# A change to a kernel

A Trainium2 kernel in raw Bass. Each change is traced through the code before it is run; then its result is given, and at the end why.

## The inputs

From the reference program:

~~~python
D_MODEL = 1024
BATCH = 1
SEQ = 256
DEPTH = 1
DEC_BATCH = 8
DEC_SEQ = 1
PAST_LEN = 256
PAGE_SIZE = 128
HEAD_DIM = 64
NSA_HEADS = 8
NSA_KV_HEADS = 2
NSA_GROUP = NSA_HEADS // NSA_KV_HEADS
CMP_BLOCK = 32
CMP_STRIDE = 16
CMP_HIDDEN = 256
SEL_BLOCK = 64
N_SEL = 8
WINDOW = 512
NSA_Q_BLOCK = 64
MOBA_HEADS = 8
MOBA_BLOCK = 256
MOBA_TOPK = 3
MOBA_Q_BLOCK = 32
N_EXPERTS = 32
TOP_K = 4
D_FF = D_MODEL
SWIGLU_LIMIT = 7.0
SWIGLU_ALPHA = 1.702
MOE_BLOCK = 128
ROPE_THETA = 10000.0
EPS = 1e-6
NEG = -1e30
POS_BIG = 1e30
kernel_name = 'nsa_moba_gated_hybrid_moe_step'
~~~

The reference program's inputs, by name, type and shape:

~~~text
x_prompt: float32 [1, 256, 1024]
x_sample: float32 [8, 1, 1024]
cache_nsa_cmp_k: float32 [20, 128, 2, 64]
cache_nsa_cmp_v: float32 [20, 128, 2, 64]
cache_nsa_sel_k: float32 [20, 128, 2, 64]
cache_nsa_sel_v: float32 [20, 128, 2, 64]
cache_nsa_win_k: float32 [8, 256, 2, 64]
cache_nsa_win_v: float32 [8, 256, 2, 64]
cache_moba_k: float32 [20, 128, 8, 64]
cache_moba_v: float32 [20, 128, 8, 64]
page_table: int32 [8, 2]
norm_attn: float32 [1024]
w_in: float32 [1024, 4888]
g_qa: float32 [64]
g_ka: float32 [3, 64]
g_kc: float32 [64]
cmp_pos_k: float32 [32, 64]
cmp_w1_k: float32 [2048, 256]
cmp_w2_k: float32 [256, 64]
cmp_pos_v: float32 [32, 64]
cmp_w1_v: float32 [2048, 256]
cmp_w2_v: float32 [256, 64]
g_qb: float32 [64]
g_kb: float32 [64]
w_up_a: float32 [512, 1024]
w_up_b: float32 [512, 1024]
w_out: float32 [1024, 1024]
norm_ffn: float32 [1024]
w_router: float32 [1024, 32]
b_router: float32 [32]
w_gu: float32 [32, 1024, 2048]
b_gu: float32 [32, 2048]
w_down: float32 [32, 1024, 1024]
b_down: float32 [32, 1024]
~~~

## The kernel

This version passes the check below. Parts that the changes do not touch are left out, as marked.

~~~python
from contextlib import ExitStack
import numpy as np
import concourse.bass as bass
from concourse import mybir
F32 = mybir.dt.float32
I32 = mybir.dt.int32
BF16 = mybir.dt.bfloat16
U32 = mybir.dt.uint32
ALU = mybir.AluOpType
ACT = mybir.ActivationFunctionType
X = mybir.AxisListType.X
P = 128
D = 1024
KC = D // P
SEQ = 256
DB = 8
TOK = SEQ + DB
NT = 3
ROWS = [P, P, DB]
PAGE = 128
N_PAGES = 2
HD = 64
HALF = HD // 2
NSA_H, NSA_G, GRP = 8, 2, 4
MOBA_H = 8
KVA = NSA_G * HD
NC = 15
CST_R = 16
HID = 256
NEXP, TOPK = 32, 4
CAP = 64
ROUNDS = -(-TOK // CAP)
TWICE = 2
PASSES = NEXP + 1
EPS = 1e-6
BIG = 1e30
LIMIT, ALPHA = 7.0, 1.702
# ... lines 38 to 45 stand in the diff
    parts = {}
    parts["ident"] = np.eye(P)
    pos = np.zeros((P, NT))
    pos[:, 0], pos[:, 1], pos[:, 2] = p, p + P, SEQ
    half = HD // 2
    inv = (np.float32(10000.0) ** (-np.arange(half, dtype=np.float32) / np.float32(half))).astype(np.float32)
    ang = pos.astype(np.float32)[:, :, None] * inv
    cos, sin = np.cos(ang.astype(np.float32)), np.sin(ang.astype(np.float32))
# ... lines 54 to 91 left out
    at, cols = {}, 0
    for name, a in parts.items():
        n = int(np.prod(a.shape[1:]))
        at[name] = (cols, a.shape[1:])
        cols += n
    packed = np.concatenate([np.asarray(a, np.float32).reshape(P, -1) for a in parts.values()], 1)
    return at, np.ascontiguousarray(packed, dtype=np.float32)
def build(nc, t, const_at, const_w):
    ctx = ExitStack()
    with ctx:
        total = 53200
        arena = ctx.enter_context(nc.sbuf_tensor("arena", [P, total], F32))
        banks = ctx.enter_context(nc.psum_tensor("banks", [P, 8, 512], F32))
        def sem(name):
            return ctx.enter_context(nc.semaphore(name))
        dve_chain, chained = sem("dve_chain"), [0]
        def settle(ins):
            ins.then_inc(dve_chain, 1)
            chained[0] += 1
            nc.vector.wait_ge(dve_chain, chained[0])
        taken = [0]
        def at(offset, *dims):
            n = int(np.prod(dims))
            assert offset + n <= total, (offset, n)
            v = arena[:, offset:offset + n]
            if len(dims) == 1:
                return v
            names = "abcd"[:len(dims)]
            return v.rearrange(f"p ({' '.join(names)}) -> p {' '.join(names)}",
                               **{k: d for k, d in zip(names[1:], dims[1:])})
# ... lines 122 to 130 left out
        cst = take(const_w)
        moe_at = taken[0]
        xnT = take(KC, TOK)
        blk_at = region(2 * 1536 + 1536)
        v_sel, v_win = take(NT, KVA), take(NT, KVA)
        v_moba = take(NT, 512)
        g_nsa = take(NT, 24)
        qaT, qbT, kbT = take(4, TOK), take(4, TOK), take(4, TOK)
        ksT, kwT = take(TOK), take(TOK)
        kcT = take(NC + 120)
        small = take(64)
        out_at = region(2 * 4 * TOK)
        k_at = region(19 * P * 2)
        d_at = region(2 * 9 * 256 + 2 * 540)
        assert taken[0] <= total, taken[0]
        def const(name):
            c, shape = const_at[name]
# ... lines 148 to 151 left out
        ident, cos, sin = const("ident"), const("cos"), const("sin")
# ... lines 153 to 156 left out
        def rows_item(src, chunks, width):
            view = src.rearrange("(c p) n -> p c n", p=P)
# ... lines 159 to 166 left out
        ring_in = [sem(f"ring_in{s}") for s in range(RING)]
        ring_count = [0] * RING
        landed = {}
        def load_item(eng, n):
            s = n % RING
            if items[n] == "up_a":
                for g in range(NSA_G):
                    dst = ring[64 * g:64 * g + 64, s, :].rearrange("p (c n) -> p c n", c=4)
                    eng.dma_start(dst, up_a[g]).then_inc(ring_in[s], 16)
                ring_count[s] += 32
            else:
                dst, src = items[n](s)
                eng.dma_start(dst, src).then_inc(ring_in[s], 16)
                ring_count[s] += 16
            landed[n] = ring_count[s]
        def slot(n, chunks):
            width = SLOT // chunks
            return ring[:, n % RING, 0:chunks * width].rearrange("p (c n) -> p c n", c=chunks)
        def promise():
            count = [0] * RING
            for n, item in enumerate(items):
                count[n % RING] += 32 if item == "up_a" else 16
# ... lines 189 to 195 stand in the diff
            if group not in stored:
# ... lines 197 to 227 stand in the diff
                    act.wait_ge(mean_done, 1)
                    nc.scalar.activation(rstd, rstd, ACT.Sqrt).then_inc(root_done, 1)
                    for c in range(1, KC, 2):
                        act.wait_ge(turned, c + 1)
# ... lines 232 to 440 stand in the diff
        c_final, c_kept, c_zero, small_in, prompt_in = sem("c_final"), sem("c_kept"), sem("c_zero"), sem("small_in"), sem("prompt_in")
        rT = [at(k_at + 2432 * i, 19, P) for i in range(2)]
        hidden = [at(d_at + 4608 + 540 * i, 2, NSA_G, 9 * NC) for i in range(2)]
        w2 = [at(blk_at + 128 * i, 2, HD) for i in range(2)]
        pos_rows = [at(blk_at + 256 + P * i, P) for i in range(2)]
        pre, cube, bend = ([at(blk_at + 512 + 1080 * a + 270 * i, 270) for i in range(4)] for a in range(3))
        kc_rows = at(blk_at + 3752, 2, P)
        kc_sq, kc_ss = at(blk_at + 4008, 2 * P), at(blk_at + 4264, 4)
        vcZ, vc_rows = at(k_at + 4096, 4, P), at(k_at + 4608, 2, P)
        pieces = [(0, NC, 0), (1, 120, 9 - 8)]
        GELU_C = float(np.sqrt(2.0 / np.pi))
# ... lines 452 to 465 stand in the diff
            @block.tensor
            def _(pe):
                pe.wait_ge(small_in, 64)
                pe.wait_ge(prompt_in, 64)
                pe.wait_ge(cache_in, 16 * 64)
                for job in range(20):
                    if job >= 4:
                        pe.wait_ge(c_out[job % 2], job // 2 - 1)
                    if job < 2:
                        mm = nc.tensor.transpose(banks[:, job % 4, 0:CST_R], pos_rows[job][0:CST_R, :], ident[0:CST_R, 0:CST_R])
# ... lines 476 to 482 stand in the diff
                    pe.wait_ge(ring_in[(6 + i) % RING], landed[6 + i])
                    for e in range(2):
                        pe.wait_ge(c_out[e], [6, 10][i])
                    for m in range(2):
                        for r in range(CST_R):
                            first = CST_R * (r % 8) + r // 8
# ... lines 489 to 508 left out
            def copies(eng, copy, e):
                for job in range(e, 20, 2):
                    eng.wait_ge(c_turned, job + 1)
                    if job < 2:
                        eng.wait_ge(c_zero, 1)
                        pairs = rT[job][:, 18, :].rearrange("p (r c) -> p c r", c=CST_R)
                        copy(pairs[:, 0:2, :], banks[:, job % 4, 0:CST_R].rearrange("p (c r) -> p c r", r=8)).then_inc(c_out[e], 1)
                    else:
                        i, q = divmod(job - 2, 9)
                        pairs = rT[i][:, 2 * q:2 * q + 2, :].rearrange("p a (r c) -> p a c r", c=CST_R)
                        copy(pairs, banks[:, job % 4, 0:2 * P].rearrange("p (a c r) -> p a c r", a=NSA_G, r=8)).then_inc(c_out[e], 1)
# ... lines 520 to 535 left out
            def _(dve):
                copies(dve, nc.vector.tensor_copy, 1)
                for k in range(4):
                    dve.wait_ge(hid_done, k + 1)
                    bank = banks[:, 4 + k, :]
# ... lines 541 to 544 left out
                for k in range(4):
                    dve.wait_ge(h_chain, k + 1)
                    view = lambda a, g: a.rearrange("p (s g c) -> p s g c", s=9, g=NSA_G)[:, :, g, :]
# ... lines 548 to 556 left out
                sq = kc_sq.rearrange("p (a d) -> p a d", d=HD)
# ... lines 558 to 563 left out
                nc.vector.tensor_tensor(x, x, head_gain[:, 6, :].unsqueeze(1).broadcast_to([P, 4, HD]), ALU.mult).then_inc(c_normed, 1)
# ... lines 565 to 577 left out
        slot_in = [sem(f"cache_slot{i}") for i in range(3)]
        q_spread, k_turned, k_out, qk_done = sem("q_spread"), sem("k_turned"), [sem("k_out_act"), sem("k_out_dve")], sem("qk_done")
        gate_e, gate_done, gate_rows, d_min, d_exp = (sem("d_" + x) for x in ("ge", "gd", "gr", "min", "exp"))
        d_prob, d_turned, d_kept, pv_done, o_out, o_turned, o_kept = (sem("d_" + x) for x in ("prob", "turned", "kept", "pv", "oout", "oturned", "okept"))
        K_NAMES = ("cache_nsa_sel_k", "cache_nsa_win_k", "cache_moba_k")
        V_NAMES = ("cache_nsa_sel_v", "cache_nsa_win_v", "cache_moba_v")
# ... lines 584 to 592 stand in the diff
                        if q - 3 < DB:
                            sp.wait_ge(k_turned, 3 * (q - 3) + 3)
                        else:
                            sp.wait_ge(pv_done, q - 3 - DB + 1)
                    dst, arrived = cache[q % 3], slot_in[q % 3]
                    for g in range(N_PAGES):
                        page = sp.value_load(pages[0:1, 2 * b + g:2 * b + g + 1], min_val=0, max_val=t["cache_moba_k"].shape[0] - 1)
                        sp.dma_start(dst[:, P * g:P * g + P], t[names[0]][page].rearrange("p h d -> p (h d)")).then_inc(arrived, 16)
                        sp.dma_start(dst[:, 512 + 512 * g:1024 + 512 * g], t[names[2]][page].rearrange("p h d -> p (h d)")).then_inc(arrived, 16)
# ... lines 602 to 604 left out
            def _(pool):
                nc.gpsimd.memset(at(d_at, 1728), 0.0).then_inc(q_spread, 1)
                nc.gpsimd.memset(at(d_at + 2368, 808), 0.0).then_inc(q_spread, 1)
            @block.tensor
            def _(pe):
                def turn_keys(b):
                    pe.wait_ge(slot_in[b % 3], 80 * (b // 3 + 1))
                    for k in range(3):
                        job = 3 * b + k
# ... lines 614 to 940 left out
        g_done, g_sig, up_done, up_scaled, merged, out_done, out_added, x_in = (sem("m_" + x) for x in ("g", "sig", "up", "scaled", "merged", "out", "added", "x"))
# ... lines 942 to 956 left out
        bias = at(m_at, 3 * D)
        bias_parts = at(m_at + 3 * D, 3 * D // 2).bitcast(BF16)
        SPLIT = 3 * NEXP
        with nc.Block() as block:
# ... lines 961 to 1030 left out
            def _(dve):
# ... lines 1032 to 1046 left out
                for j in range(4):
                    nc.vector.tensor_copy(at(k_at, D)[0:DB, 256 * j:256 * j + 256], banks[32 * j:32 * j + DB, 4, 0:256]).then_inc(out_added, 1)
                dve.wait_ge(out_added, 8)
                nc.vector.tensor_tensor(h[0:DB, 2, :], h[0:DB, 2, :], at(k_at, D)[0:DB, :], ALU.add).then_inc(out_added, 1)
# ... lines 1051 to 1055 left out
            free[k] = (a + n, b)
            return at(a, *dims)
        def etake_bf16(rows, *dims):
            n = int(np.prod(dims))
            names = "abcd"[:len(dims)]
# ... lines 1061 to 1067 stand in the diff
        acc = etake(KC, TOK)
        TAIL = 64 + DB
        tail_rows = xn2[:, 2, :]
        w_router, b_router = etake(KC, NEXP), etake(NEXP)
        logits, top8, top_f, gate4 = etake(NT, NEXP), etake(NT, 8), etake(NT, 8), etake(NT, 8)
# ... lines 1073 to 1082 left out
        S = {n: sem("e_" + n) for n in names}
        r_in, r_done, r_exp, r_counted, r_max = (sem("r_" + x) for x in ("in", "done", "exp", "counted", "max"))
        r_cast, r_left, r_tail_left, r_copied = sem("r_cast"), sem("r_left"), sem("r_tail_left"), sem("r_copied")
# ... lines 1086 to 1101 left out
                        nc.tensor.matmul(banks[:, 1, NEXP * i:NEXP * i + NEXP], const("before") if k == i else ones, chosen[:, k, :], start=(k == 0), stop=(k == i))
# ... lines 1103 to 1177 left out
        BG, BU, BX, BT, BA, BY, BS = 0, 1, 2, 3, 4, 5, 6
# ... lines 1179 to 1383 left out
                nc.tensor.matmul(banks[:, 7, 0:1], const("before"), over[:, 1:2], start=True, stop=True).then_inc(l_found, 1)
                gate_up(pe, 0, 0, 0)
                pe.wait_ge(l_wanted, 2)
                nc.tensor.matmul(banks[:, 7, 1:2], const("before"), over[:, 3:4], start=True, stop=True)
# ... lines 1388 to 1602 left out
    for name, shape in _OUTPUTS:
# ... lines 1604 to 1607 left out
~~~

## The check

Each version is built for the chip and then run in the instruction-level simulator with its race detector on. The run must end, and the outputs must be finite and agree with the reference within bounds. A version can fail by a data race, a semaphore race, a deadlock, NaN or inf, wrong values, a read of memory that it has not written, or a refusal by the build. The simulator fills memory that was never written with NaN and refuses most reads of bytes that still belong to an earlier tile.

## Change 1, to the kernel above

~~~diff
--- before.py
+++ after.py
@@ -38,8 +38,8 @@
 QSCALE = -(HD ** -0.5)
 SLOT = 4096
 RING = 6
-BLOCK_AT = [0, 512, 1024, 1304, 1816, 2328]
-BLOCK_W = [512, 512, 280, 512, 512, 512]
+BLOCK_AT = [512, 1024, 0, 1304, 1816, 2328]
+BLOCK_W = [512, 280, 512, 512, 512, 512]
 GATES_AT = 2840
 def constants():
     p = np.arange(P)
@@ -189,7 +189,7 @@
                 landed[n] = count[n % RING]
             return count
         dense_count = promise()
-        const_in, rows_in, vec_in = sem("const_in"), sem("rows_in"), sem("vec_in")
+        const_in, vec_in = sem("const_in"), sem("vec_in")
         pages_in, ffn_gain_in = sem("pages_in"), sem("ffn_gain_in")
         stored, store_count = {}, {}
         def store(eng, dst, src, group):
@@ -197,31 +197,16 @@
                 stored[group], store_count[group] = sem(f"stored_{group}"), 0
             eng.dma_start(dst, src).then_inc(stored[group], 16)
             store_count[group] += 16
-        def norm_phase(tag, src, dst, gain, scratch, first):
-            sq_done, mean_done, root_done = sem(tag + "sq"), sem(tag + "mean"), sem(tag + "root")
-            scaled = sem(tag + "scaled")
-            turned, copied = sem(tag + "turned"), sem(tag + "copied")
+        def norm_phase(src, dst, gain, scratch):
+            sq_done, mean_done, root_done = sem("n2_sq"), sem("n2_mean"), sem("n2_root")
+            scaled, turned, copied = sem("n2_scaled"), sem("n2_turned"), sem("n2_copied")
             sumsq, rstd = small[:, 0:3], small[:, 4:7]
-            cleared = sem(tag + "cleared") if first else None
             with nc.Block() as block:
                 @block.sync
                 def _(sp):
-                    if not first:
-                        sp.dma_start(gain, t["norm_ffn"].partition_broadcast(P)).then_inc(ffn_gain_in, 16)
-                    if first:
-                        sp.wait_ge(cleared, 1)
-                        sp.dma_start(src[:, 0:2, :], t["x_prompt"].rearrange("a (t p) d -> p (a t) d", p=P)).then_inc(rows_in, 16)
-                        sp.dma_start(src[0:DB, 2, :], t["x_sample"].rearrange("a b d -> (a b) d")).then_inc(rows_in, 16)
-                        sp.dma_start(gain, t["norm_attn"].partition_broadcast(P)).then_inc(vec_in, 16)
-                        sp.dma_start(cst, t["const"]).then_inc(const_in, 16)
-                        for i, v in enumerate([t["g_qa"], t["g_ka"][0], t["g_ka"][1], t["g_ka"][2], t["g_qb"], t["g_kb"], t["g_kc"]]):
-                            sp.dma_start(head_gain[:, i, :], v.partition_broadcast(P)).then_inc(vec_in, 16)
-                        for n in range(RING):
-                            load_item(sp, n)
+                    sp.dma_start(gain, t["norm_ffn"].partition_broadcast(P)).then_inc(ffn_gain_in, 16)
                 @block.scalar
                 def _(act):
-                    if first:
-                        act.wait_ge(rows_in, 32)
                     for i in range(NT):
                         nc.scalar.activation(scratch, src[:, i, :], ACT.Square, accum_out=sumsq[:, i:i + 1]).then_inc(sq_done, 1)
                         act.wait_ge(sq_done, i + 1)
@@ -232,209 +217,328 @@
                         nc.scalar.copy(xnT[:, c, :], banks[:, c, 0:TOK]).then_inc(copied, 1)
                 @block.vector
                 def _(dve):
-                    if first:
-                        nc.vector.memset(src[:, 2, :], 0.0).then_inc(cleared, 1)
-                        dve.wait_ge(vec_in, 16 * 8)
-                    else:
-                        dve.wait_ge(ffn_gain_in, 16)
+                    dve.wait_ge(ffn_gain_in, 16)
                     dve.wait_ge(sq_done, NT)
                     nc.vector.tensor_scalar(rstd, sumsq, 1.0 / D, EPS, ALU.mult, ALU.add).then_inc(mean_done, 1)
                     dve.wait_ge(root_done, 1)
                     settle(nc.vector.reciprocal(rstd, rstd))
-                    if not first:
-                        settle(nc.vector.memset(dst[:, 2, :], 0.0))
+                    settle(nc.vector.memset(dst[:, 2, :], 0.0))
                     for i in range(NT):
-                        r = P if first else ROWS[i]
+                        r = ROWS[i]
                         nc.vector.scalar_tensor_tensor(dst[0:r, i, :], src[0:r, i, :], rstd[0:r, i:i + 1], gain[0:r, :], ALU.mult, ALU.mult).then_inc(scaled, 1)
-                    if first:
-                        for i in (0, 4):
-                            settle(nc.vector.tensor_scalar(head_gain[:, i, :], head_gain[:, i, :], QSCALE, None, ALU.mult))
                     for c in range(0, KC, 2):
                         dve.wait_ge(turned, c + 1)
                         nc.vector.tensor_copy(xnT[:, c, :], banks[:, c, 0:TOK]).then_inc(copied, 1)
                 @block.tensor
                 def _(pe):
-                    if first:
-                        pe.wait_ge(const_in, 16)
                     pe.wait_ge(scaled, NT)
                     for c in range(KC):
                         for i in range(NT):
                             r = ROWS[i]
                             mm = nc.tensor.transpose(banks[:, c, P * i:P * i + r], dst[0:r, i, P * c:P * c + P], ident[0:r, 0:r])
                         mm.then_inc(turned, 1)
-        head_gain = at(out_at, 7, HD)
-        x_at = k_at
-        norm_phase("n1_", at(x_at, NT, D), at(x_at, NT, D), at(d_at, D), at(d_at + D, D), True)
-        proj_done, proj_evac, sq_done, ss_done = sem("proj_done"), sem("proj_evac"), sem("p_sq"), sem("p_ss")
-        ms_done, root_done, rope_done, v_copied = sem("p_ms"), sem("p_root"), sem("p_rope"), sem("p_vcopied")
+        head_gain, gain = at(out_at, 7, HD), at(out_at + 448, D)
+        xdT = at(out_at + 1472, KC, 32)
+        x = at(k_at, NT, D)
+        square_out = at(d_at + 4608, D)
+        eps, sumsq, rstd = small[:, 8:9], small[:, 0:3], small[:, 4:7]
+        pages = small[:, 16:32].bitcast(I32)
+        x_in, gain_in, n_root, n_scaled, n_turned = [sem(f"n_x{i}") for i in range(NT)], sem("n_gain"), sem("n_root"), sem("n_scaled"), sem("n_turned")
+        n_sq, n_kept, n_clear, n_gains = sem("n_sq"), [sem(f"n_kept{i}") for i in range(NT)], sem("n_clear"), sem("n_gains")
+        proj_done, tile_out, dec_out, ss_done = sem("proj_done"), sem("p_tile_out"), sem("p_dec_out"), sem("p_ss")
+        root_done, rope_done, v_copied = sem("p_root"), sem("p_rope"), sem("p_vcopied")
         p_turned, p_copied = sem("p_turned"), sem("p_copied")
-        cache_in, rows_cleared = sem("cache_in"), sem("rows_cleared")
-        raw = [at(blk_at + 1536 * i, NT, 512) for i in range(2)]
-        squares, xcos, xsin = at(blk_at + 3072, 1536), at(k_at, 1536), at(k_at + 1536, 1536)
-        head_ss = at(k_at + 3072, 24)
-        segs = [(0, 0, 8, 0), (1, 0, 2, 1), (1, 256, 2, 2), (2, 0, 2, 3), (3, 0, 8, 4), (4, 0, 8, 5)]
-        turns = {
-            0: [(qaT[:, j, :], P * j) for j in range(4)],
-            1: [(ksT, 256)],
-            2: [(kwT, 0)],
-            3: [(qbT[:, j, :], P * j) for j in range(4)],
-            4: [(kbT[:, j, :], P * j) for j in range(4)],
-        }
-        turns_before = [0, 4, 5, 6, 10, 14]
-        stores = {1: [("k_c", 0, KVA), ("v_c", 128, KVA), ("k_s", 256, KVA), ("v_s", 384, KVA)],
-                  2: [("k_w", 0, KVA), ("v_w", 128, KVA)],
-                  4: [("k_b", 0, 512)], 5: [("v_b", 0, 512)]}
-        for n in stores:
+        cache_in = sem("cache_in")
+        ROW = 2 * 512 + P
+        raw = [at(blk_at + ROW * i, ROW) for i in range(4)]
+        squares, xcos, xsin = [at(k_at + ROW * i, ROW) for i in range(2)], at(k_at + 2 * ROW, ROW), at(k_at + 3 * ROW, ROW)
+        head_ss = [at(k_at + 4 * ROW + 18 * i, 18) for i in range(2)]
+        def tiles(row, w=512):
+            return row[:, 0:1024].rearrange("p (t c) -> p t c", t=2)[:, :, 0:w]
+        def decoded(row):
+            return row[:, 1024:ROW]
+        K_CMP, K_WIN, Q_A, Q_B, K_B, V_B = range(6)
+        segs = {K_CMP: [(0, 1, slice(0, 32)), (256, 2, slice(64, 96))], K_WIN: [(0, 3, slice(0, 32))]}
+        whole_gain = {Q_A: 0, Q_B: 4, K_B: 5}
+        dec_copies = {K_CMP: 1, K_WIN: 2, V_B: 4}
+        jobs_of = {K_CMP: 1, K_WIN: 1, Q_A: 3, Q_B: 3, K_B: 3}
+        jobs_before = [0, 1, 2, 5, 8]
+        turned_in = {2: [K_CMP, K_WIN], 3: [Q_A], 4: [Q_B], 5: [K_B]}
+        turned_to = {Q_A: qaT, Q_B: qbT, K_B: kbT}
+        stores = {K_CMP: [("k_c", 0, 0), ("v_c", 128, 1), ("k_s", 256, 2), ("v_s", 384, 3)], K_WIN: [("k_w", 0, 0), ("v_w", 128, 1)]}
+        for n in (K_CMP, K_WIN, K_B, V_B):
             stored[n], store_count[n] = sem(f"stored_{n}"), 0
-        cmp_rows = [at(d_at + 2304 * i, 9, NSA_G, 2 * HD).rearrange("p s g (two d) -> p s g two d", two=2) for i in range(2)]
+        cmp_rows = [at(d_at + 2304 * i, 9, NSA_G, 2 * HD) for i in range(2)]
         with nc.Block() as block:
             @block.sync
             def _(sp):
-                pages = at(k_at + 3100, 16).bitcast(I32)
+                for i in range(2):
+                    sp.dma_start(x[:, i, :], t["x_prompt"][0, P * i:P * i + P, :]).then_inc(x_in[i], 16)
+                    if i == 0:
+                        sp.dma_start(gain, t["norm_attn"].partition_broadcast(P)).then_inc(gain_in, 16)
+                        sp.dma_start(cst, t["const"]).then_inc(const_in, 16)
+                sp.dma_start(x[0:DB, 2, :], t["x_sample"].rearrange("a b d -> (a b) d")).then_inc(x_in[2], 16)
+                load_item(sp, 0)
+                for i, v in enumerate([t["g_qa"], t["g_ka"][0], t["g_ka"][1], t["g_ka"][2], t["g_qb"], t["g_kb"], t["g_kc"]]):
+                    sp.dma_start(head_gain[:, i, :], v.partition_broadcast(P)).then_inc(vec_in, 16)
                 sp.dma_start(pages[0:1, :], t["page_table"].rearrange("a b -> (a b)").unsqueeze(0)).then_inc(pages_in, 16)
+                for n in range(1, RING):
+                    load_item(sp, n)
                 sp.wait_ge(pages_in, 16)
-                for b in range(DB):
-                    for g in range(N_PAGES):
-                        page = sp.value_load(pages[0:1, 2 * b + g:2 * b + g + 1], min_val=0, max_val=t["cache_nsa_cmp_k"].shape[0] - 1)
-                        for kv, name in enumerate(("cache_nsa_cmp_k", "cache_nsa_cmp_v")):
-                            for group in range(NSA_G):
-                                sp.dma_start(cmp_rows[kv][64 * g:64 * g + 64, 1 + b, group],
-                                             t[name][page].rearrange("(p two) g d -> p g two d", two=2)[:, group]).then_inc(cache_in, 16)
+                def cached(batches):
+                    for b in batches:
+                        for g in range(N_PAGES):
+                            page = sp.value_load(pages[0:1, 2 * b + g:2 * b + g + 1], min_val=0, max_val=t["cache_nsa_cmp_k"].shape[0] - 1)
+                            for kv, name in enumerate(("cache_nsa_cmp_k", "cache_nsa_cmp_v")):
+                                for group in range(NSA_G):
+                                    sp.dma_start(cmp_rows[kv][64 * g:64 * g + 64, 1 + b, group].rearrange("p (two d) -> p two d", two=2),
+                                                 t[name][page].rearrange("(p two) g d -> p g two d", two=2)[:, group]).then_inc(cache_in, 16)
+                def keep_kv(n):
+                    sp.wait_ge(rope_done, n + 1)
+                    for name, c, j in stores[n]:
+                        p_out, s_out = t["p_" + name], t["s_" + name]
+                        store(sp, p_out.rearrange("a (t p) h d -> p (a t) (h d)", p=P), tiles(raw[n])[:, :, c:c + KVA], n)
+                        dst = s_out.rearrange("a b h d -> (a b) (h d)") if n == K_CMP else s_out[:, SEQ, :, :].rearrange("a h d -> a (h d)")
+                        store(sp, dst, decoded(raw[n])[32 * j:32 * j + DB, :], n)
+                cached(range(0, 4))
                 for n in range(6):
                     sp.wait_ge(proj_done, 3 * (n + 1))
                     load_item(sp, n + RING)
-                    if n in stores:
-                        sp.wait_ge(rope_done, n + 1) if n < 5 else sp.wait_ge(proj_evac, 36)
-                        for name, c, w in stores[n]:
-                            p_out, s_out = t["p_" + name], t["s_" + name]
-                            store(sp, p_out.rearrange("a (t p) h d -> p (a t) (h d)", p=P), raw[n % 2][:, 0:2, c:c + w], n)
-                            dst = s_out.rearrange("a b h d -> (a b) (h d)") if name not in ("k_w", "v_w") else None
-                            if name in ("k_w", "v_w"):
-                                dst = s_out[:, SEQ, :, :].rearrange("a h d -> a (h d)")
-                            store(sp, dst, raw[n % 2][0:DB, 2, c:c + w], n)
+                    if n == 1:
+                        keep_kv(K_CMP)
+                        cached(range(4, DB))
+                    if n == 2:
+                        keep_kv(K_WIN)
+                sp.wait_ge(rope_done, 5)
+                store(sp, t["p_k_b"].rearrange("a (t p) h d -> p (a t) (h d)", p=P), tiles(raw[0]), K_B)
+                for j in range(4):
+                    store(sp, t["s_k_b"].rearrange("a b h d -> (a b) (h d)")[:, P * j:P * j + P], decoded(raw[0])[32 * j:32 * j + DB, :], K_B)
+                sp.wait_ge(tile_out, 4 * 5 + 2)
+                sp.wait_ge(dec_out, 2 * 5 + 7)
+                store(sp, t["p_v_b"].rearrange("a (t p) h d -> p (a t) (h d)", p=P), v_moba[:, 0:2, :], V_B)
+                store(sp, t["s_v_b"].rearrange("a b h d -> (a b) (h d)"), v_moba[0:DB, 2, :], V_B)
                 for name, src in (("s_k_w", "cache_nsa_win_k"), ("s_v_w", "cache_nsa_win_v")):
                     store(sp, t[name][:, 0:SEQ].rearrange("b s h d -> b (s h d)"), t[src].rearrange("b s h d -> b (s h d)"), "windows")
             @block.tensor
             def _(pe):
+                pe.wait_ge(const_in, 16)
+                for i in range(NT):
+                    r = ROWS[i]
+                    pe.wait_ge(n_scaled, i + 1)
+                    for c in range(KC):
+                        out = banks[:, 2 * i + c // 4, P * (c % 4):P * (c % 4) + P] if i < 2 else banks[:, 6, DB * c:DB * c + DB]
+                        mm = nc.tensor.transpose(out, x[0:r, i, P * c:P * c + P], ident[0:r, 0:r])
+                        if c % 4 == 3:
+                            mm.then_inc(n_turned, 1)
                 def project(n):
                     w = BLOCK_W[n]
                     weights = ring[:, n % RING, 0:KC * w].rearrange("p (c n) -> p c n", c=KC)
-                    pe.wait_ge(ring_in[n % RING], landed[n])
+                    def columns(c):
+                        return weights[:, c, :].rearrange("p (g j d) -> p j g d", g=NSA_G, j=GRP) if n == Q_A else weights[:, c, :]
+                    for i in range(2):
+                        if n == 0:
+                            pe.wait_ge(n_kept[i], 2)
+                        if i == 0:
+                            pe.wait_ge(ring_in[n % RING], landed[n])
+                        if n >= 2:
+                            pe.wait_ge(tile_out, 4 * (n - 2) + 2 * i + 2)
+                        out = banks[:, 2 * (n % 2) + i, 0:w]
+                        if n == Q_A:
+                            out = out.rearrange("p (j g d) -> p j g d", g=NSA_G, j=GRP)
+                        for c in range(KC):
+                            mm = nc.tensor.matmul(out, xnT[:, c, P * i:P * i + P], columns(c), start=(c == 0), stop=(c == KC - 1))
+                        mm.then_inc(proj_done, 1)
+                    if n == 0:
+                        pe.wait_ge(n_kept[2], 2)
                     if n >= 2:
-                        pe.wait_ge(proj_evac, 6 * (n - 1))
-                    for i in range(2):
-                        for c in range(KC):
-                            mm = nc.tensor.matmul(banks[:, 2 * (n % 2) + i, 0:w], xnT[:, c, P * i:P * i + P], weights[:, c, :],
-                                                  start=(c == 0), stop=(c == KC - 1))
-                        mm.then_inc(proj_done, 1)
-                    q = w // 4
+                        pe.wait_ge(dec_out, 2 * (n - 1) + [0, 0, 1, 3, 3, 3][n])
                     for c in range(KC):
                         for j in range(4):
-                            mm = nc.tensor.matmul(banks[32 * j:32 * j + DB, 4 + n % 2, 0:q], xnT[:, c, SEQ:TOK],
-                                                  weights[:, c, q * j:q * j + q], start=(c == 0), stop=(c == KC - 1),
-                                                  tile_position=(0, 32 * j))
+                            q = min(w - P * j, P)
+                            if q <= 0:
+                                continue
+                            out, part = banks[32 * j:32 * j + 32, 4 + n % 2, 0:q], weights[:, c, P * j:P * j + q]
+                            if n == Q_A:
+                                out, part = out.rearrange("p (g d) -> p g d", g=NSA_G), columns(c)[:, j]
+                            mm = nc.tensor.matmul(out, xdT[:, c, :], part, start=(c == 0), stop=(c == KC - 1), tile_position=(0, 32 * j))
                     mm.then_inc(proj_done, 1)
                 def turn(n):
                     pe.wait_ge(rope_done, n + 1)
-                    for k, (_, c0) in enumerate(turns[n]):
-                        job = turns_before[n] + k
+                    row = raw[n % 4]
+                    for k in range(jobs_of[n]):
+                        job = jobs_before[n] + k
                         if job >= 2:
                             pe.wait_ge(p_copied, job - 1)
-                        for i in range(NT):
-                            r = ROWS[i]
-                            mm = nc.tensor.transpose(banks[:, 6 + job % 2, P * i:P * i + r], raw[n % 2][0:r, i, c0:c0 + P], ident[0:r, 0:r])
+                        bank = banks[:, 6 + job % 2, :]
+                        if n in (K_CMP, K_WIN):
+                            c0 = 256 if n == K_CMP else 0
+                            for i in range(2):
+                                nc.tensor.transpose(bank[:, P * i:P * i + P], tiles(row)[:, i, c0:c0 + P], ident)
+                            mm = nc.tensor.transpose(bank[:, 256:384], decoded(row), ident)
+                        elif k < 2:
+                            for j in range(2):
+                                for i in range(2):
+                                    c0 = P * (2 * k + j)
+                                    mm = nc.tensor.transpose(bank[:, 256 * j + P * i:256 * j + P * i + P], tiles(row)[:, i, c0:c0 + P], ident)
+                        else:
+                            mm = nc.tensor.transpose(bank[:, 0:P], decoded(row), ident)
                         mm.then_inc(p_turned, 1)
                 for n in range(6):
                     project(n)
-                    if n >= 1:
-                        turn(n - 1)
+                    for m in turned_in.get(n, []):
+                        turn(m)
             @block.scalar
             def _(act):
+                for i in range(NT):
+                    r = ROWS[i]
+                    act.wait_ge(x_in[i], 16)
+                    nc.scalar.activation(square_out[0:r, :], x[0:r, i, :], ACT.Square, accum_out=sumsq[0:r, i:i + 1]).then_inc(n_sq, 1)
+                    act.wait_ge(n_sq, i + 1)
+                    if i == 0:
+                        act.wait_ge(n_clear, 1)
+                    nc.scalar.activation(rstd[0:r, i:i + 1], sumsq[0:r, i:i + 1], ACT.Sqrt, scale=1.0 / D, bias=eps[0:r, :]).then_inc(n_root, 1)
+                for i in range(2):
+                    act.wait_ge(n_turned, 2 * i + 1)
+                    nc.scalar.copy(xnT[:, 0:4, P * i:P * i + P], banks[:, 2 * i, :].rearrange("p (c n) -> p c n", c=4)).then_inc(n_kept[i], 1)
                 def evacuate(n):
                     w = BLOCK_W[n]
-                    q = w // 4
-                    if n >= 2:
-                        act.wait_ge(p_turned, turns_before[n - 1])
-                        act.wait_ge(v_copied, [0, 0, 0, 1, 3, 3][n])
-                        if n - 2 in stores:
-                            act.wait_ge(stored[n - 2], 32 * len(stores[n - 2]))
+                    if n == K_B:
+                        act.wait_ge(p_turned, 1)
+                        act.wait_ge(v_copied, 1)
+                        act.wait_ge(stored[K_CMP], 32 * len(stores[K_CMP]))
+                    if n < V_B and n >= 2:
+                        act.wait_ge(ss_done, n - 1)
                     for i in range(2):
                         act.wait_ge(proj_done, 3 * n + i + 1)
-                        nc.scalar.copy(raw[n % 2][:, i, 0:w], banks[:, 2 * (n % 2) + i, 0:w]).then_inc(proj_evac, 1)
+                        src = banks[:, 2 * (n % 2) + i, 0:w]
+                        if n == V_B:
+                            nc.scalar.copy(v_moba[:, i, :], src).then_inc(tile_out, 1)
+                            continue
+                        nc.scalar.copy(tiles(raw[n % 4], w)[:, i, :], src).then_inc(tile_out, 1)
+                        nc.scalar.activation(tiles(squares[n % 2], w)[:, i, :], src, ACT.Square).then_inc(tile_out, 1)
                     act.wait_ge(proj_done, 3 * n + 3)
-                    for j in range(4):
-                        nc.scalar.copy(raw[n % 2][0:DB, 2, q * j:q * j + q], banks[32 * j:32 * j + DB, 4 + n % 2, 0:q]).then_inc(proj_evac, 1)
-                def roots(s):
-                    nh = segs[s][2]
-                    act.wait_ge(ms_done, s + 1)
-                    nc.scalar.activation(head_ss[:, 0:NT * nh], head_ss[:, 0:NT * nh], ACT.Sqrt).then_inc(root_done, 1)
+                    bank = banks[:, 4 + n % 2, :]
+                    if n < V_B:
+                        rows = 64 if n == K_WIN else P
+                        if n == 0:
+                            act.wait_ge(n_clear, 5)
+                        nc.scalar.copy(decoded(raw[n % 4])[0:rows, :], bank[0:rows, 0:P]).then_inc(dec_out, 1)
+                        nc.scalar.activation(decoded(squares[n % 2])[0:rows, :], bank[0:rows, 0:P], ACT.Square).then_inc(dec_out, 1)
+                    if n == K_CMP:
+                        nc.scalar.copy(v_sel[0:DB, 2, :], bank[96:96 + DB, 0:P]).then_inc(dec_out, 1)
+                    if n == K_WIN:
+                        nc.scalar.copy(v_win[0:DB, 2, :], bank[32:32 + DB, 0:P]).then_inc(dec_out, 1)
+                        nc.scalar.copy(g_nsa[0:DB, 2, :], bank[64:64 + DB, 0:24]).then_inc(dec_out, 1)
+                    if n == V_B:
+                        for j in range(4):
+                            nc.scalar.copy(v_moba[0:DB, 2, P * j:P * j + P], bank[32 * j:32 * j + DB, 0:P]).then_inc(dec_out, 1)
+                def roots(n):
+                    act.wait_ge(ss_done, n + 1)
+                    nc.scalar.activation(head_ss[n % 2], head_ss[n % 2], ACT.Sqrt, scale=1.0 / HD, bias=eps).then_inc(root_done, 1)
                 def copies(n):
-                    for k, (dst, _) in enumerate(turns[n]):
-                        job = turns_before[n] + k
+                    for k in range(jobs_of[n]):
+                        job = jobs_before[n] + k
                         act.wait_ge(p_turned, job + 1)
-                        nc.scalar.copy(dst, banks[:, 6 + job % 2, 0:TOK]).then_inc(p_copied, 1)
-                act.wait_ge(rows_cleared, 2)
-                evacuate(0)
-                roots(0)
-                evacuate(1)
-                for n in range(1, 6):
-                    for s, seg in enumerate(segs):
-                        if seg[0] == n:
-                            roots(s)
-                    copies(n - 1)
-                    if n + 1 < 6:
-                        evacuate(n + 1)
+                        bank = banks[:, 6 + job % 2, :]
+                        if n in (K_CMP, K_WIN):
+                            dst, j = (ksT, 2) if n == K_CMP else (kwT, 0)
+                            nc.scalar.copy(dst[:, 0:SEQ], bank[:, 0:SEQ])
+                            nc.scalar.copy(dst[:, SEQ:TOK], bank[:, 256 + 32 * j:256 + 32 * j + DB]).then_inc(p_copied, 1)
+                        elif k < 2:
+                            nc.scalar.copy(turned_to[n][:, 2 * k:2 * k + 2, 0:SEQ], bank.rearrange("p (j c) -> p j c", j=2)).then_inc(p_copied, 1)
+                        else:
+                            nc.scalar.copy(turned_to[n][:, :, SEQ:TOK], bank[:, 0:P].rearrange("p (j b) -> p j b", j=4)[:, :, 0:DB]).then_inc(p_copied, 1)
+                for n in range(6):
+                    evacuate(n)
+                    for m in turned_in.get(n, []):
+                        copies(m)
+                    if n < V_B:
+                        roots(n)
             @block.gpsimd
             def _(pool):
-                for n in range(6):
-                    pool.wait_ge(proj_evac, 6 * (n + 1))
-                    for s, (blk, c0, nh, _) in enumerate(segs):
-                        if blk != n:
-                            continue
-                        if s >= 1:
-                            pool.wait_ge(ss_done, s)
-                        x = raw[n % 2][:, :, c0:c0 + nh * HD]
-                        nc.gpsimd.tensor_tensor(squares[:, 0:NT * nh * HD].rearrange("p (t c) -> p t c", t=NT), x, x, ALU.mult).then_inc(sq_done, 1)
-                    if n == 1:
-                        nc.gpsimd.tensor_copy(v_sel, raw[1][:, :, 384:512]).then_inc(v_copied, 1)
-                    if n == 2:
-                        nc.gpsimd.tensor_copy(v_win, raw[0][:, :, 128:256]).then_inc(v_copied, 1)
-                        nc.gpsimd.tensor_copy(g_nsa, raw[0][:, :, 256:280]).then_inc(v_copied, 1)
-                    if n == 5:
-                        nc.gpsimd.tensor_copy(v_moba, raw[1]).then_inc(v_copied, 1)
+                nc.gpsimd.memset(eps, EPS).then_inc(n_clear, 1)
+                nc.gpsimd.memset(xdT, 0.0).then_inc(n_clear, 1)
+                nc.gpsimd.memset(g_nsa, 0.0).then_inc(n_clear, 1)
+                nc.gpsimd.memset(decoded(raw[K_WIN]), 0.0).then_inc(n_clear, 1)
+                nc.gpsimd.memset(head_ss[K_WIN], 1.0).then_inc(n_clear, 1)
+                pool.wait_ge(n_clear, 5)
+                pool.wait_ge(tile_out, 4)
+                nc.gpsimd.tensor_copy(v_sel[:, 0:2, :], tiles(raw[K_CMP])[:, :, 384:512]).then_inc(v_copied, 1)
+                pool.wait_ge(tile_out, 8)
+                nc.gpsimd.tensor_copy(v_win[:, 0:2, :], tiles(raw[K_WIN])[:, :, 128:256]).then_inc(v_copied, 1)
+                nc.gpsimd.tensor_copy(g_nsa[:, 0:2, :], tiles(raw[K_WIN])[:, :, 256:280]).then_inc(v_copied, 1)
             @block.vector
             def _(dve):
-                for i in range(2):
-                    nc.vector.memset(raw[i][:, 2, :], 0.0).then_inc(rows_cleared, 1)
-                for s, (n, c0, nh, gi) in enumerate(segs):
-                    x = raw[n % 2][:, :, c0:c0 + nh * HD].rearrange("p t (h d) -> p t h d", d=HD)
-                    full = [P, NT, nh, HD]
-                    view = lambda a: a[:, 0:NT * nh * HD].rearrange("p (t h d) -> p t h d", t=NT, h=nh)
-                    ss = head_ss[:, 0:NT * nh].rearrange("p (t h) -> p t h", t=NT)
-                    dve.wait_ge(sq_done, s + 1)
-                    nc.vector.tensor_reduce(ss, view(squares), X, ALU.add).then_inc(ss_done, 1)
-                    dve.wait_ge(ss_done, s + 1)
-                    nc.vector.tensor_scalar(ss, ss, 1.0 / HD, EPS, ALU.mult, ALU.add).then_inc(ms_done, 1)
-                    dve.wait_ge(root_done, s + 1)
+                for i in range(NT):
+                    r = ROWS[i]
+                    dve.wait_ge(n_root, i + 1)
+                    settle(nc.vector.reciprocal(rstd[0:r, i:i + 1], rstd[0:r, i:i + 1]))
+                    if i == 0:
+                        dve.wait_ge(gain_in, 16)
+                    nc.vector.scalar_tensor_tensor(x[0:r, i, :], x[0:r, i, :], rstd[0:r, i:i + 1], gain[0:r, :], ALU.mult, ALU.mult).then_inc(n_scaled, 1)
+                    if i >= 1:
+                        dve.wait_ge(n_turned, 2 * i)
+                        nc.vector.tensor_copy(xnT[:, 4:8, P * (i - 1):P * i], banks[:, 2 * i - 1, :].rearrange("p (c n) -> p c n", c=4)).then_inc(n_kept[i - 1], 1)
+                dve.wait_ge(n_turned, 6)
+                dve.wait_ge(n_clear, 5)
+                for dst in (xdT[:, :, 0:DB], xnT[:, :, SEQ:TOK]):
+                    nc.vector.tensor_copy(dst, banks[:, 6, 0:KC * DB].rearrange("p (c b) -> p c b", c=KC)).then_inc(n_kept[2], 1)
+                dve.wait_ge(vec_in, 16 * 7)
+                for i in (0, 4):
+                    settle(nc.vector.tensor_scalar(head_gain[:, i, :], head_gain[:, i, :], QSCALE, None, ALU.mult))
+                def turned_by(x, angle, shape, xc, xs, rows):
+                    lo = shape[:-1] + [HALF]
+                    c, s = (a[rows] for a in angle)
+                    nc.vector.tensor_tensor(xc, x, c.broadcast_to(shape), ALU.mult)
+                    nc.vector.tensor_tensor(xs[..., 0:HALF], x[..., HALF:HD], s[..., 0:HALF].broadcast_to(lo), ALU.mult)
+                    return nc.vector.tensor_tensor(xs[..., HALF:HD], x[..., 0:HALF], s[..., HALF:HD].broadcast_to(lo), ALU.mult)
+                by_tile = [a[:, 0:2, :].unsqueeze(2) for a in (cos, sin)]
+                by_head = [a[:, 2, :].unsqueeze(1) for a in (cos, sin)]
+                for n in range(5):
+                    row, ss = raw[n % 4], head_ss[n % 2]
+                    dve.wait_ge(tile_out, 4 * n + 4)
+                    dve.wait_ge(dec_out, 2 * n + 2 + [0, 1, 3, 3, 3][n])
+                    if n == K_WIN:
+                        for i in range(2):
+                            nc.vector.tensor_reduce(ss[:, 8 * i:8 * i + 4], tiles(squares[1])[:, i, 0:256].rearrange("p (h d) -> p h d", d=HD), X, ALU.add)
+                        nc.vector.tensor_reduce(ss[0:32, 16:18], decoded(squares[1])[0:32, :].rearrange("p (h d) -> p h d", d=HD), X, ALU.add).then_inc(ss_done, 1)
+                    else:
+                        nc.vector.tensor_reduce(ss, squares[n % 2].rearrange("p (h d) -> p h d", d=HD), X, ALU.add).then_inc(ss_done, 1)
+                    dve.wait_ge(root_done, n + 1)
                     settle(nc.vector.reciprocal(ss, ss))
-                    settle(nc.vector.tensor_tensor(x, x, ss.unsqueeze(3).broadcast_to(full), ALU.mult))
-                    settle(nc.vector.tensor_tensor(x, x, head_gain[:, gi, :].unsqueeze(1).unsqueeze(1).broadcast_to(full), ALU.mult))
-                    nc.vector.tensor_tensor(view(xcos), x, cos.unsqueeze(2).broadcast_to(full), ALU.mult)
-                    lo = [P, NT, nh, HALF]
-                    nc.vector.tensor_tensor(view(xsin)[:, :, :, 0:HALF], x[:, :, :, HALF:HD], sin[:, :, 0:HALF].unsqueeze(2).broadcast_to(lo), ALU.mult)
-                    settle(nc.vector.tensor_tensor(view(xsin)[:, :, :, HALF:HD], x[:, :, :, 0:HALF], sin[:, :, HALF:HD].unsqueeze(2).broadcast_to(lo), ALU.mult))
-                    if s == 0:
-                        pairs = x.rearrange("p t (j g) d -> p t j g d", g=NSA_G)
-                        for g in range(NSA_G):
-                            last = nc.vector.tensor_tensor(pairs[:, :, :, g, :], view(xcos)[:, :, GRP * g:GRP * g + GRP, :],
-                                                           view(xsin)[:, :, GRP * g:GRP * g + GRP, :], ALU.add)
+                    if n in segs:
+                        for c0, g, rows in segs[n]:
+                            h = c0 // HD
+                            wide, thin = [P, 2, 2, HD], [32, 2, HD]
+                            a = tiles(row)[:, :, c0:c0 + P].rearrange("p t (h d) -> p t h d", d=HD)
+                            b = decoded(row)[rows].rearrange("p (h d) -> p h d", d=HD)
+                            ra = ss[:, 0:16].rearrange("p (t h) -> p t h", t=2)[:, :, h:h + 2].unsqueeze(3).broadcast_to(wide)
+                            rb = ss[rows, 16:18].unsqueeze(2).broadcast_to(thin)
+                            nc.vector.tensor_tensor(a, a, ra, ALU.mult)
+                            settle(nc.vector.tensor_tensor(b, b, rb, ALU.mult))
+                            gg = head_gain[:, g, :].unsqueeze(1)
+                            nc.vector.tensor_tensor(a, a, gg.unsqueeze(1).broadcast_to(wide), ALU.mult)
+                            settle(nc.vector.tensor_tensor(b, b, gg[rows].broadcast_to(thin), ALU.mult))
+                            ca, sa = (v[:, 0:256].rearrange("p (t h d) -> p t h d", t=2, d=HD) for v in (xcos, xsin))
+                            cb, sb = (v[rows, 256:384].rearrange("p (h d) -> p h d", d=HD) for v in (xcos, xsin))
+                            turned_by(a, by_tile, wide, ca, sa, slice(0, P))
+                            settle(turned_by(b, by_head, thin, cb, sb, rows))
+                            nc.vector.tensor_tensor(a, ca, sa, ALU.add)
+                            last = nc.vector.tensor_tensor(b, cb, sb, ALU.add)
+                            if c0 != segs[n][-1][0]:
+                                settle(last)
                     else:
-                        last = nc.vector.tensor_tensor(x, view(xcos), view(xsin), ALU.add)
-                    if s == len(segs) - 1 or segs[s + 1][0] != n:
-                        last.then_inc(rope_done, 1)
-                        dve.wait_ge(rope_done, n + 1)
-                    else:
-                        settle(last)
+                        full, wide, thin = [P, 18, HD], [P, 2, 8, HD], [P, 2, HD]
+                        heads = lambda v: v.rearrange("p (h d) -> p h d", d=HD)
+                        split = lambda v: (v[:, 0:1024].rearrange("p (t h d) -> p t h d", t=2, d=HD), v[:, 1024:ROW].rearrange("p (h d) -> p h d", d=HD))
+                        settle(nc.vector.tensor_tensor(heads(row), heads(row), ss.unsqueeze(2).broadcast_to(full), ALU.mult))
+                        settle(nc.vector.tensor_tensor(heads(row), heads(row), head_gain[:, whole_gain[n], :].unsqueeze(1).broadcast_to(full), ALU.mult))
+                        (a, b), (ca, cb), (sa, sb) = split(row), split(xcos), split(xsin)
+                        turned_by(a, by_tile, wide, ca, sa, slice(0, P))
+                        settle(turned_by(b, by_head, thin, cb, sb, slice(0, P)))
+                        last = nc.vector.tensor_tensor(row, xcos, xsin, ALU.add)
+                    last.then_inc(rope_done, 1)
+                    dve.wait_ge(rope_done, n + 1)
         c_turned, c_out = sem("c_turned"), [sem("c_copied_act"), sem("c_copied_dve")]
         hid_done, h_chain, bent, h_ready = sem("hid_done"), sem("h_chain"), sem("bent"), sem("h_ready")
         packed_done, rows_out, c_ms, c_root, c_normed = sem("packed_done"), sem("rows_out"), sem("c_ms"), sem("c_root"), sem("c_normed")
@@ -452,14 +556,15 @@
         with nc.Block() as block:
             @block.sync
             def _(sp):
-                for n in stores:
-                    sp.wait_ge(stored[n], 32 * len(stores[n]))
+                for n in (K_CMP, K_WIN, K_B, V_B):
+                    sp.wait_ge(stored[n], store_count[n])
                 for i, kv in enumerate("kv"):
                     sp.dma_start(pos_rows[i][0:CST_R, :], t["cmp_pos_" + kv].rearrange("(p two) d -> p (two d)", two=2)).then_inc(small_in, 16)
                     sp.dma_start(w2[i], t["cmp_w2_" + kv].rearrange("(m p) d -> p m d", p=P)).then_inc(small_in, 16)
                 for i, name in enumerate(("p_k_c", "p_v_c")):
-                    for g in range(NSA_G):
-                        sp.dma_start(cmp_rows[i][:, 0, g], t[name].rearrange("a (p two) g d -> (a p) g two d", two=2)[:, g]).then_inc(prompt_in, 16)
+                    for group in range(NSA_G):
+                        sp.dma_start(cmp_rows[i][:, 0, group].rearrange("p (two d) -> p two d", two=2),
+                                     t[name].rearrange("a (p two) g d -> (a p) g two d", two=2)[:, group]).then_inc(prompt_in, 16)
                 for i in range(2):
                     sp.wait_ge(hid_done, 2 * (i + 1))
                     load_item(sp, 6 + i + RING)
@@ -476,7 +581,7 @@
                     else:
                         i, q = divmod(job - 2, 9)
                         for g in range(NSA_G):
-                            mm = nc.tensor.transpose(banks[:, job % 4, P * g:P * g + P], cmp_rows[i][:, q, g].rearrange("p two d -> p (two d)"), ident)
+                            mm = nc.tensor.transpose(banks[:, job % 4, P * g:P * g + P], cmp_rows[i][:, q, g], ident)
                     mm.then_inc(c_turned, 1)
                 for i in range(2):
                     w1 = slot(6 + i, 16)
@@ -584,9 +689,7 @@
         with nc.Block() as block:
             @block.sync
             def _(sp):
-                pages = at(k_at + 3100, 16).bitcast(I32)
-                sp.dma_start(pages[0:1, :], t["page_table"].rearrange("a b -> (a b)").unsqueeze(0)).then_inc(pages_in, 16)
-                sp.wait_ge(pages_in, 32)
+                sp.wait_ge(pages_in, 16)
                 for q in range(2 * DB):
                     b, names = q % DB, (K_NAMES if q < DB else V_NAMES)
                     if q >= 3:
@@ -1061,7 +1164,7 @@
             return etake(-(-n // 2)).bitcast(BF16)[0:rows, 0:n].rearrange(
                 f"p ({' '.join(names)}) -> p {' '.join(names)}", **{k: d for k, d in zip(names[1:], dims[1:])})
         xn2 = at(d_at, NT, D)
-        norm_phase("n2_", h, xn2, at(k_at, D), at(k_at + D, D), False)
+        norm_phase(h, xn2, at(k_at, D), at(k_at + D, D))
         free.append((k_at, d_at))
         x_parts = etake_bf16(P, 2, 3, D)
         tail_parts = etake_bf16(P, D)
~~~

### Trace

1. Hunks in order.
 - Block order: `BLOCK_AT`/`BLOCK_W` put K_CMP (512, w 512), K_WIN (1024, w 280) and Q_A (0, w 512) first.
 - Semaphores: `rows_in` goes.
 - `norm_phase` keeps only its second use, with `n2_` semaphores.
 - First norm and projection merge into one block. Buffers: `x`, `squares`, `xcos`, `xsin`, `head_ss` in `k_at`; `raw` ×4 in `blk_at`; `head_gain`, `gain`, `xdT` in `out_at`; `eps`, `pages` in `small`. PSUM: banks 0-7. Semaphores: `n_*`, `tile_out`, `dec_out`, `ss_done`, `rope_done`, `stored`.
 - Compression block: waits on `store_count`; `cmp_rows` loses a dimension.
 - Decode block: reuses `pages`, wait 16.
 - The `norm_phase` call loses its tag.

2. Do the regions hold? ROW = 1152. In `k_at` (4864 words) `squares` take 0-2303, `xcos` 2304-3455, `xsin` 3456-4607, `head_ss` 4608-4643. `raw` is 4·1152 = 4608, exactly 2·1536+1536. `out_at` uses 448+1024+256 = 1728 of 2112. `square_out` ends at 4608+1024 = 5632 of 5688, past `cmp_rows` (4608). All fit. `x` (0-3071) underlies `squares` and part of `xcos`. ACT's first square follows `proj_done`, and PE issues all transposes of `x` before any projection. The Trainium skill's TensorE page says matmuls complete in program order, so `x` is dead by then.

3. First norm, tile 0. ACT waits `x_in[0]`, squares into `sumsq`, waits `n_sq` 1 and `n_clear` 1, then takes the root with `bias=eps`; Pool's first memset is `eps`. DVE waits `n_root` 1, settles the reciprocal, waits `gain_in` and scales. Tile 2 uses 8 rows throughout, so its unloaded rows stay unread. PE waits `const_in`, then `n_scaled` i+1. `n_turned` rises twice per tile: 2i+1 covers bank 2i (ACT), 2i+2 covers bank 2i+1 (DVE reads bank 1 at `n_turned` 2 and bank 3 at 4), and 6 covers bank 6. Counts and banks agree.

4. Does projection 0 overwrite bytes still being copied? Bank 0 and bank 1 are written only after `n_kept[0]` 2 and `n_kept[1]` 2 respectively, one increment from ACT and one from DVE, which also frees banks 2 and 3. The decode matmul waits `n_kept[2]` 2, when both copies of bank 6 are done. `xdT` columns 8-31 come from a Pool memset and DVE waits `n_clear` 5 before filling 0-7. Closed.

5. Counts. `tile_out` rises 4 per block for n<5, then 2: 22, the `4 * 5 + 2` awaited. `dec_out` rises 3, 4, 2, 2, 2, 4, running 3, 7, 9, 11, 13, 17. DVE waits 2, 5, 9, 11, 13; each is the copy and square of its own block. PE waits for n=2..5: 2+1=3, 4+3=7, 6+3=9, 8+3=11, all of block n-2. The final wait is 10+7 = 17. Tile banks: n=2, i=0 waits 2, which is the copy and square of block 0 tile 0. Closed.

6. Reuse of `raw` and `squares`. K_B goes into `raw[0]` after `p_turned` 1, `v_copied` 1 and `stored[K_CMP]` 128: four names times two stores times 16. `p_turned` 1 follows `rope_done` 1. Squares for n≥2 wait `ss_done` n-1, the reduction of n-2. `raw[1]` belongs only to K_WIN because V_B goes straight to `v_moba`.

7. Can it deadlock? PE runs projections 0, 1, 2, then turns K_CMP and K_WIN. ACT runs evacuate 0, roots 0, evacuate 1, roots 1, evacuate 2, copies. The turns need `rope_done` 2, which needs `root_done` 2, already issued. Q_A's turn after projection 3 needs `root_done` 3, issued before evacuate 3. K_B's turn needs roots 4, issued before evacuate 5. SP's store of K_CMP sits at n=1 and needs only `rope_done` 1; evacuate 4 then receives its stores. No cycle.

8. K_WIN's partial columns. `min(280 - P*j, P)` gives 128, 128, 24, skip. ACT reads rows 0:64 by 128 and rows 64:72 by 24, all written. Rows 64-127 of `decoded(raw[1])` are zeroed before (`n_clear` 5), so the full transpose is finite. `head_ss[1]` is set to 1.0, reductions fill 0:4, 8:12 and rows 0:32 of 16:18, and the root over 18 columns reads initialised words. Q_A and the others reduce all 18 heads.

9. Values. Q_A weights go from `(g j d)` to `j g d`, matching the old `pairs` order; its decode quadrant j holds heads (2j, 2j+1) in that order. Quadrant j transposes to columns 32j..32j+7, which `[:, :, 0:DB]` takes. K_CMP's `k_s` is quadrant 2: rows 64:96, gain 2, copied from 256+64. `v_s` is at 96, `v_w` at 32. The angles of column 2 are SEQ on every partition. Zero padding rows give sqrt(EPS), hence finite reciprocals.

10. Vector operands: `b`, `rb`, gain and angles share `rows`, so both SBUF inputs start in one quadrant, as the Trainium skill's VectorE page advises. Read-after-write pairs pass through `settle` or `rope_done`; the unsettled `a` operations precede a settled one on the same strict queue. Pool touches SBUF only.

11. Rows 8-127 of tile 2 in `v_sel`, `v_win` and `v_moba` are no longer written, while `g_nsa` is cleared explicitly. Does a later read take whole tiles? Those lines are left out. Likewise `pages` must survive in `small[:, 16:32]` until the decode block; printed users take only columns 0-8 before then. `at`-based buffers of the compression block avoid `small`.

12. Compression: waits are 128, 64, 80 and 32, matching the stores. The prompt and cache loads fill the same two halves through rearranged views; `cmp_rows[i][:, q, g]` is the same 128 columns. `cache_in` still gets 64·16. `norm_phase` retains all its non-first lines.

13. Forecast: no fault follows from the printed lines. The riskiest access is the reuse of `raw[0]` for K_B, closed by `act.wait_ge(stored[K_CMP], 32 * len(stores[K_CMP]))` with its two neighbouring waits. The remaining doubt is a hidden full-tile read of the value buffers. A pass is expected.

Verdict before the run: it passes the check (chance of passing: 77 in 100).

### Result

The version passed the check. It also gave the right result on a Trainium2 chip.

## Why change 1 passed

A near version failed with a data race:

~~~text
RaceCondition: Serialization hazard (Pool instruction with Q7 core 6 writing SBUF partitions 96-111 then Pool instruction with Q7 core 0 writing SBUF partitions 96-111): the earlier instruction is Pool instruction #7 and engine Pool is only synchronized with Pool instructions through #4 when the current instruction issues; two Q7 cores both reading, or both writing, the same 16 SBUF partitions at the same time can corrupt data and hang the Pool engine (seen on trn2 hardware). Make the Pool engine wait for the earlier instruction's completion before it issues the current one.
Earlier instruction:
[cut]
~~~

From that version to this one (the hunks that bear on the fault; 2 others are left out):

~~~diff
--- before.py
+++ after.py
@@ -420,5 +420,7 @@
                     bank = banks[:, 4 + n % 2, :]
                     if n < V_B:
-                        rows = 96 if n == K_WIN else P
+                        rows = 64 if n == K_WIN else P
+                        if n == 0:
+                            act.wait_ge(n_clear, 5)
                         nc.scalar.copy(decoded(raw[n % 4])[0:rows, :], bank[0:rows, 0:P]).then_inc(dec_out, 1)
                         nc.scalar.activation(decoded(squares[n % 2])[0:rows, :], bank[0:rows, 0:P], ACT.Square).then_inc(dec_out, 1)
@@ -458,6 +460,7 @@
                 nc.gpsimd.memset(xdT, 0.0).then_inc(n_clear, 1)
                 nc.gpsimd.memset(g_nsa, 0.0).then_inc(n_clear, 1)
-                nc.gpsimd.memset(decoded(raw[K_WIN])[96:P, :], 0.0).then_inc(n_clear, 1)
-                pool.wait_ge(n_clear, 4)
+                nc.gpsimd.memset(decoded(raw[K_WIN]), 0.0).then_inc(n_clear, 1)
+                nc.gpsimd.memset(head_ss[K_WIN], 1.0).then_inc(n_clear, 1)
+                pool.wait_ge(n_clear, 5)
                 pool.wait_ge(tile_out, 4)
                 nc.gpsimd.tensor_copy(v_sel[:, 0:2, :], tiles(raw[K_CMP])[:, :, 384:512]).then_inc(v_copied, 1)
~~~

The easiest place to break is Pool's run of memsets, issued with no wait between them. The rule, from the message, is that two Q7 cores must not write the same 16 partitions while the earlier Pool instruction is unfinished; a core is counted from the operand's start partition.

In the near version `nc.gpsimd.memset(decoded(raw[K_WIN])[96:P, :], 0.0)` starts at partition 96, so core 0 writes 96-111. A preceding full-height memset, likely `nc.gpsimd.memset(g_nsa, 0.0)`, writes 96-111 with core 6. The message names exactly these cores and partitions; the part that describes the instructions is cut here.

Here `nc.gpsimd.memset(decoded(raw[K_WIN]), 0.0)` starts at 0, as do its neighbours, so each core keeps its own 16 partitions. The skill's warning about stale reads across cores is met the same way.

The taller memset now also covers rows that ACT copies into. `act.wait_ge(n_clear, 5)` at n == 0 orders that copy after all five memsets. With `rows = 64`, ACT also leaves out bank rows 64-95, where K_WIN's matmul fills only 24 columns; the near version would likely have read unwritten PSUM there (the message shown reports only the race).

The trace in hindsight. The forecast was right. Recounted: `tile_out` 22, `dec_out` 17, store waits 128, 64, 80 and 32, `cache_in` 16·64.

Steps 4 to 8 closed the semaphore, bank and buffer risks, and step 8 relied on the memsets and `n_clear` 5. The gap is in step 10: it said only that Pool "touches SBUF only" and never compared start partitions of adjacent Pool instructions, where the near version failed. Step 13 picked the reuse of `raw[0]` instead.

Step 11 rested on left-out readers of `v_sel`, `v_win`, `v_moba` and on `pages` surviving; the pass settles both doubts for these inputs.

To carry over. When a change adds Pool memsets with no wait between them, compare their start partitions: a slice starting at 96 beside a full-height one puts two Q7 cores on the same 16 partitions. If the slice is widened to start at 0, check that the engine writing the extra rows waits for the memset.
